# A change to a kernel

A Trainium2 kernel in raw Bass. Each change is traced through the code before it is run; then its result is given, and at the end why.

## The inputs

From the reference program:

~~~python
D_MODEL = 1024
BATCH = 1
SEQ = 256
DEPTH = 4
N_MIXERS = 3
N_A = (DEPTH + 2) // 3
N_B = (DEPTH + 1) // 3
N_C = DEPTH // 3
NORM_EPS = 1e-6
A_INNER = 2 * D_MODEL
A_HEADS = 4
A_DH = A_INNER // A_HEADS
A_CONV = 4
A_CHUNK = 64
A_IN_COLS = 2 * A_INNER + 2 * A_HEADS
B_HEADS = 16
B_DH = D_MODEL // B_HEADS
B_GROUPS = 4
B_QPG = B_HEADS // B_GROUPS
B_KV = B_GROUPS * B_DH
B_CMP_LEN = 32
B_CMP_STRIDE = 16
B_PHI_HIDDEN = 256
B_SEL_LEN = 64
B_TOPN = 16
B_N_LOCAL = 2
B_WINDOW = 512
B_SEL_QBLK = 32
B_IN_COLS = B_HEADS * B_DH + 6 * B_KV + 3 * B_HEADS
FORCE_SCORE = 1e9
C_PATTERNS = ((128, 1), (512, 4), (2048, 16))
C_HEADS = 16
C_DH = D_MODEL // C_HEADS
C_GROUP_W = C_HEADS * C_DH
C_IN_COLS = 3 * len(C_PATTERNS) * C_GROUP_W
BAND_QBLK = 128
F_HIDDEN = 2816
F_CONV = 3
kernel_name = 'hybrid_mlstm_nsa_dilated_convffn'
~~~

The reference program's inputs, by name, type and shape:

~~~text
x: float32 [1, 256, 1024]
norm_mix: float32 [4, 1024]
norm_ffn: float32 [4, 1024]
norm_final: float32 [1024]
a_w_in: float32 [2, 1024, 4104]
a_b_gate: float32 [2, 8]
a_conv_w: float32 [2, 4, 2048]
a_conv_b: float32 [2, 2048]
a_wq: float32 [2, 4, 512, 512]
a_wk: float32 [2, 4, 512, 512]
a_wv: float32 [2, 4, 512, 512]
a_gn: float32 [2, 2048]
a_skip: float32 [2, 2048]
a_w_out: float32 [2, 2048, 1024]
b_w_in: float32 [1, 1024, 2608]
b_b_gate: float32 [1, 48]
b_pe_k: float32 [1, 32, 64]
b_pe_v: float32 [1, 32, 64]
b_phik_w1: float32 [1, 2048, 256]
b_phik_b1: float32 [1, 256]
b_phik_w2: float32 [1, 256, 64]
b_phiv_w1: float32 [1, 2048, 256]
b_phiv_b1: float32 [1, 256]
b_phiv_w2: float32 [1, 256, 64]
b_w_out: float32 [1, 1024, 1024]
c_w_in: float32 [1, 1024, 9216]
c_w_out: float32 [1, 1024, 1024]
f_w_up: float32 [4, 1024, 5632]
f_conv_w: float32 [4, 3, 5632]
f_conv_b: float32 [4, 5632]
f_w_down: float32 [4, 2816, 1024]
~~~

## The kernel

This version passes the check below. Parts that the changes do not touch are left out, as marked.

~~~python
import concourse.bass as bass
from concourse import mybir
from contextlib import ExitStack
P = 128
T = 256
TT = T // P
D = 1024
KT = D // P
DEPTH = 4
EPS = 1e-6
NEG = -1e30
F_HIDDEN = 2816
FC = F_HIDDEN // 256
# ... lines 14 to 17 left out
A_TAPS = 4
A_TILES = A_INNER // P
A_HT = A_DH // P
# ... lines 21 to 23 left out
DH = D // B_HEADS
# ... lines 25 to 30 left out
C_QUADS = 4
# ... lines 32 to 36 left out
AHEAD = 2
fp32 = mybir.dt.float32
f32r = mybir.dt.float32r
ALU = mybir.AluOpType
# ... lines 41 to 48 stand in the diff
              decay_diff=A_HEADS, decay_exp=A_HEADS, decay_masked=A_HEADS, scores_made=A_HEADS,
# ... lines 50 to 67 stand in the diff
class Stage:
    def __init__(self, kind, layer, unit, base):
        self.kind, self.layer, self.unit, self.base = kind, layer, unit, base
    @property
    def first(self):
        return self.unit == 0
    @property
    def gain(self):
        return (self.layer % DEPTH) * KT + (self.layer // DEPTH) * DEPTH * KT
    def __getitem__(self, name):
        return self.base.get(name, 0)
def stages_of(plan):
    unit, base, out = 0, {}, []
# ... lines 81 to 86 left out
def build(nc, a, out, plan):
    STAGES, N_UNITS, TOTAL = stages_of(plan)
    ctx = ExitStack()
    with ctx:
        def sb(name, shape, dt=fp32):
            return ctx.enter_context(nc.sbuf_tensor(name, shape, dt))
        def sem(name):
            return ctx.enter_context(nc.semaphore(name))
        raw = [sb(f"raw{i}", [P, UNIT]) for i in range(RING)]
        w_hi = [sb(f"w_hi{i}", [P, UNIT], f32r) for i in range(RING)]
        w_lo = [sb(f"w_lo{i}", [P, UNIT], f32r) for i in range(RING)]
        h = sb("h", [P, TT, D])
# ... lines 99 to 105 stand in the diff
        ident = sb("ident", [P, P])
        key_first = sb("key_first", [P, P])
        zeros = sb("zeros", [P, 512])
        residue4 = sb("residue4", [4, P])
        residue16 = sb("residue16", [16, P])
        mask_c = sb("mask_c", [P, C_SCORES])
        mask_b = sb("mask_b", [P, 800])
        has_cmp = sb("has_cmp", [P, 1])
        zero_r = sb("zero_r", [P, 512], f32r)
# ... lines 115 to 121 left out
        prod = sb("prod", [P, 2, T])
        g_hi = sb("g_hi", [P, 2, T], f32r)
        g_lo = sb("g_lo", [P, 2, T], f32r)
        GATE, VAL = 4, 5
# ... lines 126 to 222 left out
        ps = ctx.enter_context(nc.psum_tensor("ps", [P, 8, 512], fp32))
        unit_loaded = [sem(f"unit_loaded{i}") for i in range(RING)]
        hi_ready = sem("hi_ready")
        lo_ready = sem("lo_ready")
        unit_used = sem("unit_used")
        x_loaded = sem("x_loaded")
# ... lines 229 to 231 left out
        masks_filled = sem("masks_filled")
# ... lines 233 to 243 left out
        cols_ready = sem("cols_ready")
# ... lines 245 to 264 left out
        S = {n: sem(n) for n in names}
# ... lines 266 to 269 left out
        def slot(u):
            return u % RING
        block = ctx.enter_context(nc.Block())
        @block.sync
        def _(sp):
            def load(u, src, passed=0):
                k = slot(u)
                if u >= RING or not isinstance(passed, int):
                    sp.wait_ge(lo_ready, passed + (u - RING + 1))
                dst = raw[k][:, :].rearrange("p (b n) -> p b n", n=src.shape[-1])
                sp.dma_start(dst, src).then_inc(unit_loaded[k], 16)
            def ffn(st):
                L, u = st.layer, st.unit
                def gate(i):
                    return up_w[L][:, :, bass.ds(i * 256, 256)]
                def val(i):
# ... lines 286 to 300 stand in the diff
                w_in = a["a_w_in"][j].rearrange("(kt p) n -> p kt n", p=P)
                w_out = a["a_w_out"][j].rearrange("(h c b p) n -> h c p b n", c=2, b=2, p=P)
                def inner(h, c, at):
# ... lines 304 to 306 left out
                def head(h, b, passed, more):
                    load(b, head_w("a_wv", h), passed)
                    load(b + 1, head_w("a_wq", h), passed)
                    load(b + 2, head_w("a_wk", h), passed)
# ... lines 311 to 321 left out
                with sp.Fori(1, A_HEADS - 1) as h:
                    head(h, u + 2, h * 9, True)
                head(A_HEADS - 1, u + 2 + 9 * (A_HEADS - 1), 0, False)
            def nsa(st):
                u = st.unit
                w_in = a["b_w_in"][0].rearrange("(kt p) n -> p kt n", p=P)
                w_out = a["b_w_out"][0].rearrange("(c b p) n -> c p b n", b=2, p=P)
                def kv(n):
                    return w_in[:, :, D + n * B_KV:D + (n + 1) * B_KV]
# ... lines 331 to 337 stand in the diff
                    sp.dma_start(b_w2[:, n, :, :], a[name][0].rearrange("(c p) n -> p c n", p=P)).then_inc(b_params_loaded, 16)
                order = [kv(0), kv(1), kv(2), phi("b_phik_w1", 0), phi("b_phik_w1", 1), kv(3),
                         phi("b_phiv_w1", 0), phi("b_phiv_w1", 1), kv(4), kv(5)]
                order += [w_in[:, :, 256 * g:256 * (g + 1)] for g in range(B_GROUPS)]
                order += [w_out[c] for c in range(4)]
                for n, src in enumerate(order):
                    load(u + n, src)
            def dilated(st):
                u = st.unit
# ... lines 347 to 366 left out
            for t in range(TT):
                sp.wait_ge(out_ready, t + 1)
                sp.dma_start(out[0, t * P:(t + 1) * P, :], hs[:, t, :]).then_inc(out_stored, 16)
            sp.wait_ge(out_stored, 16 * TT)
        @block.gpsimd
        def _(pool):
            pool.memset(ident[:, :], 0.0).then_inc(ident_ready, 1)
# ... lines 374 to 388 left out
            pool.wait_ge(masks_filled, 2)
            def keep(at, pattern, base, mult):
                pool.affine_select(out=at, in_=at, compare_op=ALU.is_ge, fill=NEG, base=base, pattern=pattern,
                                   channel_multiplier=mult).then_inc(masks_ready, 1)
# ... lines 393 to 397 left out
            keep(mask_b[:, T:T + 16], [[-16, 16]], -31, 1)
            keep(mask_b[:, 528:544], [[-16, 16]], P - 31, 1)
            keep(mask_b[:, 544:800].rearrange("p (g n) -> p g n", g=2), [[0, 2], [-1, P]], 0, 1)
# ... lines 401 to 411 stand in the diff
                with pool.Fori(0, A_HEADS) as h:
                    pool.wait_ge(S["decay_exp"], h + (st["decay_exp"] + 1))
                    for t in range(TT):
                        at = weights[:, t, t * P:(t + 1) * P]
                        ins = pool.tensor_tensor(at, at, key_first[:, :], ALU.mult)
# ... lines 417 to 419 left out
            for st in STAGES:
                if st.kind in ("norm", "last"):
# ... lines 422 to 425 left out
        def _(act):
            for t in range(TT):
                act.dma_start(h[:, t, :], a["x"][0, t * P:(t + 1) * P, :]).then_inc(x_loaded, 16)
            act.dma_start(final_gain[:, :], a["norm_final"].rearrange("(o n) -> o n", o=1).to_broadcast([P, D])).then_inc(gain_loaded, 16)
# ... lines 430 to 438 left out
            def split_high(u, passed=0):
                if u >= N_UNITS:
                    return
                k = slot(u)
                act.wait_ge(unit_loaded[k], passed * 16 // RING + 16 * (u // RING + 1))
# ... lines 444 to 459 stand in the diff
                    act.wait_ge(S["turned"], st["turned"] + kt // 2 + 1)
                    act.activation(hn_hi[:, kt, :], ps[:, 4 + kt // 2, (kt % 2) * T:(kt % 2 + 1) * T], ACT.Copy,
                                   scale=col(0, st.gain + kt)).then_inc(S["hn_hi_ready"], 1)
            def ffn(st):
                L, u = st.layer, st.unit
                act.preload_act_table(ACT.Silu)
                def last_tap(i, which, bank, tile):
                    acc = acc_gate if which == "gate" else acc_val
                    for n in range(2):
                        ins = act.activation(acc[:, n, :], ps[:, bank, n * T:(n + 1) * T], ACT.Identity,
# ... lines 470 to 497 stand in the diff
                act.activation(gate_hi[:, :, :], gate_pad[:, :, :], ACT.Copy).then_inc(S["gates_split"], 1)
                def conv_start(h, c, bank):
                    for n in range(2):
                        act.activation(xc[:, 2 * c + n, :], ps[:, bank, n * T:(n + 1) * T], ACT.Identity,
                                       scale=col(1, h * A_HT + (j * A_TAPS * A_TILES + 3 * A_TILES + 2 * c + n)),
                                       bias=col(2, h * A_HT + (j * A_TILES + 2 * c + n)))
                    act.activation(xm_hi[:, 2 * c:2 * c + 2, :], ps[:, bank, :], ACT.Copy).then_inc(S["xm_acc"], 1)
                def conv_end(h, c):
                    act.wait_ge(S["xm_taps"], h * 12 + (st["xm_taps"] + 6 * c + 6))
                    at = slice(2 * c, 2 * c + 2)
                    act.activation(xc[:, at, :], xc[:, at, :], ACT.Silu).then_inc(S["xc_ready"], 1)
                    act.wait_ge(S["xc_ready"], h * 2 + (st["xc_ready"] + c + 1))
                    act.activation(xc_hi[:, at, :], xc[:, at, :], ACT.Copy).then_inc(S["xc_hi_ready"], 1)
                def head(h, b, passed, more):
                    for n in range(A_HT):
                        ins = act.activation(skipped[:, n, :], xc[:, n, :], ACT.Copy,
                                             scale=col(2, h * A_HT + (4 * A_TILES + j * A_TILES + n)))
# ... lines 515 to 517 left out
                    act.activation(weights[:, 1, P:T], weights[:, 1, P:T], ACT.Exp, scale=-1.0).then_inc(S["decay_exp"], 1)
                    split_high(b + 2, passed)
                    act.wait_ge(unit_used, passed + (b + 1))
                    act.activation(v_s[:, :, :], ps[:, 4:6, :], ACT.Copy).then_inc(S["v_ready"], 1)
                    split_high(b + 3, passed)
                    act.wait_ge(unit_used, passed + (b + 2))
                    act.activation(q_t[:, :, :], ps[:, 6:8, :], ACT.Copy, scale=float(A_DH) ** -0.5).then_inc(S["q_ready"], 1)
# ... lines 525 to 537 left out
                    act.activation(y_hi[:, :, :], y_all[:, :, :], ACT.Copy).then_inc(S["y_hi_ready"], 1)
# ... lines 539 to 549 left out
                act.wait_ge(S["gate_rows"], st["gate_rows"] + 4)
                act.activation(expf[:, :], absf[:, :], ACT.Exp, scale=-1.0).then_inc(S["gate_acts"], 1)
                act.wait_ge(S["gate_acts"], st["gate_acts"] + 1)
                act.activation(logf[:, :], expf[:, :], ACT.Ln, bias=1.0).then_inc(S["gate_acts"], 1)
# ... lines 554 to 561 left out
                act.wait_ge(S["gates_spread"], st["gates_spread"] + 1)
                act.activation(floor_col[:, :, :], ps[:, 0, 8:16], ACT.Exp, scale=-1.0).then_inc(S["gate_cols"], 1)
                act.activation(top_all[:, :, :], ps[:, 6:8, :], ACT.Copy).then_inc(S["gate_cols"], 1)
                act.wait_ge(S["gate_cols"], st["gate_cols"] + 3)
# ... lines 566 to 568 left out
            def nsa(st):
                u = st.unit
                act.wait_ge(b_params_loaded, 64)
                act.activation(b_gate_hi[:, :, :], b_gate_raw[:, :, :], ACT.Copy).then_inc(S["b_gates_split"], 1)
# ... lines 573 to 578 left out
                ins.then_inc(S["b_cmp_copied"], 1)
# ... lines 580 to 618 left out
                for g in range(B_GROUPS):
                    act.wait_ge(unit_used, u + 11 + g)
                    act.activation(b_q[:, 2 * g:2 * g + 2, :], ps[:, (4, 5, 0, 1)[g], :], ACT.Copy,
                                   scale=float(DH) ** -0.5).then_inc(S["b_q_ready"], 1)
# ... lines 623 to 637 left out
                def turned(g, m):
                    act.wait_ge(S["b_turned"], g * B_PER + (m + 1))
                    act.activation(b_pt[:, m % 2, 0:512], ps[:, 3, :], ACT.Copy).then_inc(S["b_pt_act"], 1)
                with act.Fori(0, B_GROUPS) as g:
# ... lines 642 to 646 left out
                    act.activation(b_sgate[:, :], b_gates[:, bass.ds(g * B_PER, B_PER), :].rearrange("p h n -> p (h n)"),
                                   ACT.Copy).then_inc(S["b_staged"], 1)
                    exps(g, 0)
                    for m in range(B_PER):
# ... lines 651 to 653 left out
                        if m % 2:
                            act.wait_ge(S["b_out"], g * B_PER + (m + 1))
                            act.activation(b_o_hi[:, bass.ds(g * 2 + m // 2, 1), :].rearrange("p o t -> p (o t)"),
                                           ps[:, 6 + m // 2, 0:T], ACT.Copy).then_inc(S["b_o_hi"], 1)
                for c in range(4):
                    split_high(u + 16 + c)
            def dilated(st):
                u = st.unit
                act.preload_act_table(ACT.Exp)
                def evacuate(i, x, passed):
# ... lines 664 to 666 left out
                    if part == 0:
                        act.activation(c_v[:, g, :, :], ps[:, 2, :], ACT.Copy).then_inc(S["c_v_ready"], 1)
                    if part == 1:
                        act.activation(c_q[:, g, :, :], ps[:, 0, :], ACT.Copy, scale=float(DH) ** -0.5).then_inc(S["c_q_ready"], 1)
# ... lines 671 to 675 left out
                def turned(i, m):
                    act.wait_ge(S["c_turned"], i * 4 + (m + 1))
                    act.activation(c_pt[:, m % 2, 0:512], ps[:, 3, :], ACT.Copy)
                    act.activation(c_pt[:, m % 2, 1024:C_PT], ps[:, 5, 0:P], ACT.Copy).then_inc(S["c_pt_act"], 1)
                with act.Fori(0, C_QUADS) as i:
# ... lines 681 to 685 left out
                    for m in range(4):
# ... lines 687 to 689 left out
                        if m % 2:
                            act.wait_ge(S["c_out"], i * 4 + (m + 1))
                            act.activation(c_o_hi[:, bass.ds(i * 2 + m // 2, 1), :].rearrange("p o t -> p (o t)"),
                                           ps[:, 6 + m // 2, 0:T], ACT.Copy).then_inc(S["c_o_hi"], 1)
                for c in range(4):
                    split_high(u + 9 * C_QUADS + 2 + c)
            for u in range(AHEAD):
                split_high(u)
            for st in STAGES:
                if st.kind == "norm":
                    norm(st)
# ... lines 701 to 703 left out
                    dilated(st)
                if st.kind == "a":
                    mlstm(st)
# ... lines 707 to 713 stand in the diff
            dve.memset(mask_c[:, :], 0.0)
            dve.memset(mask_b[:, :], 0.0)
            dve.memset(has_cmp[:, :], 1.0).then_inc(masks_zeroed, 1)
# ... lines 717 to 719 left out
            for b in range(3):
                dve.wait_ge(rows_turned, b + 1)
                dve.tensor_copy(cols[:, b * 512:(b + 1) * 512], ps[:, b, :]).then_inc(cols_ready, 1)
            dve.wait_ge(residues_turned, 1)
            dve.wait_ge(masks_zeroed, 1)
            for n in range(2):
                dve.tensor_scalar(mask_c[:, (n + 1) * P:(n + 2) * P], ps[:, 3, n * P:(n + 1) * P], -1.0, -NEG, ALU.add, ALU.mult)
                for half_at in range(2):
                    at = C_T0 + (n + 1) * T + half_at * P
                    ins = dve.tensor_scalar(mask_c[:, at:at + P], ps[:, 3, n * P:(n + 1) * P], -1.0, -NEG, ALU.add, ALU.mult)
                ins.then_inc(masks_filled, 1)
            def split_low(u, passed=0):
                if u >= N_UNITS:
                    return
                k = slot(u)
# ... lines 735 to 762 stand in the diff
                L, u = st.layer, st.unit
                def earlier_taps(i, which, bank, tile):
                    dve.wait_ge(S[which + "_acc"], i + (st[which + "_acc"] + 1))
                    acc = acc_gate if which == "gate" else acc_val
                    for tap, back in ((1, 1), (0, 2)):
                        for n in range(2):
                            at = (4 if tap < 2 else 5) + 2 * L
                            dve.scalar_tensor_tensor(
                                out=acc[:, n, back:T], in0=ps[:, bank, n * T:(n + 1) * T - back],
                                scalar=col(at, i * 2 + (tap * 2 * F_TILES + tile + n)), in1=acc[:, n, back:T],
# ... lines 773 to 800 stand in the diff
                dve.memset(ones[:, :], 1.0)
                dve.memset(gate_pad[:, :, :], 0.0).then_inc(gates_zeroed, 1)
                dve.wait_ge(gates_zeroed, j + 1)
# ... lines 804 to 808 left out
                dve.wait_ge(S["gates_split"], st["gates_split"] + 1)
                dve.tensor_tensor(gate_lo[:, :, :], gate_pad[:, :, :], gate_hi[:, :, :].bitcast(fp32),
                                  ALU.subtract).then_inc(S["gates_split"], 1)
                dve.wait_ge(S["gates_made"], st["gates_made"] + 1)
                dve.tensor_scalar(log_i[:, :], ps[0:A_HEADS, 6, 0:T], gate_bias[:, j, 0:1], None, ALU.add).then_inc(S["gate_rows"], 1)
                dve.tensor_copy(cum_f[:, :], ps[32:32 + A_HEADS, 6, 0:T]).then_inc(S["gate_rows"], 1)
                dve.wait_ge(S["gate_rows"], rows_at + 2)
                dve.tensor_scalar(forget[:, :], cum_f[:, :], gate_bias[:, j, 1:2], None, ALU.add).then_inc(S["gate_rows"], 1)
                dve.wait_ge(S["gate_rows"], rows_at + 3)
                dve.scalar_tensor_tensor(out=absf[:, :], in0=forget[:, :], scalar=-1.0, in1=forget[:, :],
                                         op0=ALU.mult, op1=ALU.max).then_inc(S["gate_rows"], 1)
                dve.wait_ge(S["gate_acts"], st["gate_acts"] + 2)
                dve.scalar_tensor_tensor(out=forget[:, :], in0=forget[:, :], scalar=0.0, in1=logf[:, :],
                                         op0=ALU.min, op1=ALU.subtract).then_inc(S["gate_rows"], 1)
                dve.wait_ge(S["gate_rows"], rows_at + 5)
                dve.tensor_tensor_scan(cum_f[:, :], forget[:, :], zeros[0:A_HEADS, 0:T], 0.0, ALU.add, ALU.add).then_inc(S["gate_rows"], 1)
                dve.wait_ge(S["gate_rows"], rows_at + 6)
                dve.tensor_tensor(source[:, :], log_i[:, :], cum_f[:, :], ALU.subtract).then_inc(S["gate_rows"], 1)
                dve.wait_ge(S["gate_rows"], rows_at + 7)
                dve.tensor_tensor_scan(top[:, :], source[:, :], zeros[0:A_HEADS, 0:T], 0.0, ALU.max, ALU.max).then_inc(S["gate_rows"], 1)
                dve.wait_ge(S["gate_rows"], rows_at + 8)
                dve.tensor_tensor(stab[:, :], cum_f[:, :], top[:, :], ALU.add).then_inc(S["gate_rows"], 1)
                def conv(h, c, bank):
                    dve.wait_ge(S["xm_acc"], h * 2 + (st["xm_acc"] + c + 1))
                    dve.tensor_tensor(xm_lo[:, 2 * c:2 * c + 2, :], ps[:, bank, :].rearrange("p (n t) -> p n t", n=2),
                                      xm_hi[:, 2 * c:2 * c + 2, :].bitcast(fp32), ALU.subtract).then_inc(S["xm_lo_ready"], 1)
                    for back in range(1, A_TAPS):
# ... lines 836 to 838 left out
                        for n in range(2):
                            acc = xc[:, 2 * c + n, back:T]
                            dve.scalar_tensor_tensor(
                                out=acc, in0=ps[:, bank, n * T:(n + 1) * T - back],
                                scalar=col(1, h * A_HT + (j * A_TAPS * A_TILES + tap * A_TILES + 2 * c + n)), in1=acc,
                                op0=ALU.mult, op1=ALU.add).then_inc(S["xm_taps"], 1)
                def conv_low(h, c):
                    dve.wait_ge(S["xc_hi_ready"], h * 2 + (st["xc_hi_ready"] + c + 1))
                    at = slice(2 * c, 2 * c + 2)
                    dve.tensor_tensor(xc_lo[:, at, :], xc[:, at, :], xc_hi[:, at, :].bitcast(fp32),
                                      ALU.subtract).then_inc(S["xc_lo_ready"], 1)
                def normalise(h):
# ... lines 851 to 875 left out
                    dve.tensor_tensor(h_scale[:, :], den_rec[:, :], var_rs[:, :], ALU.mult).then_inc(scale_ready, 1)
# ... lines 877 to 881 left out
                def gate_output(h):
# ... lines 883 to 885 left out
                    for n in range(A_HT):
                        dve.scalar_tensor_tensor(out=y_all[:, n, :], in0=ps[:, 6 + n // 2, (n % 2) * T:(n % 2 + 1) * T],
                                                 scalar=col(2, h * A_HT + (2 * A_TILES + j * A_TILES + n)),
                                                 in1=o_gate[:, n, :], op0=ALU.mult, op1=ALU.mult).then_inc(S["y_steps"], 1)
# ... lines 890 to 934 left out
                dve.tensor_copy(source_col[:, :, :], ps[:, 0, 0:8].rearrange("p (t h) -> p t h", t=TT)).then_inc(S["gate_cols"], 1)
# ... lines 936 to 939 left out
            def nsa(st):
# ... lines 941 to 1013 left out
                def scale(g, m):
# ... lines 1015 to 1025 left out
                def turned(g, m):
# ... lines 1027 to 1029 left out
                with dve.Fori(0, B_GROUPS) as g:
# ... lines 1031 to 1033 left out
                    for m in range(B_PER):
# ... lines 1035 to 1039 left out
                        if m % 2:
                            dve.wait_ge(S["b_o_hi"], g * 2 + (m // 2 + 1))
                            pair = bass.ds(g * 2 + m // 2, 1)
                            dve.tensor_tensor(b_o_lo[:, pair, :].rearrange("p o t -> p (o t)"), ps[:, 6 + m // 2, 0:T],
                                              b_o_hi[:, pair, :].rearrange("p o t -> p (o t)").bitcast(fp32),
                                              ALU.subtract).then_inc(S["b_o_lo"], 1)
                for c in range(4):
                    split_low(u + 16 + c)
            def dilated(st):
                u = st.unit
                dve.wait_ge(masks_ready, 8)
                def mask(i, m):
# ... lines 1052 to 1059 left out
                    dve.tensor_scalar(c_nm[:, m % 2, :], c_mx[:, m % 2, :], -1.0, None, ALU.mult).then_inc(S["c_neg"], 1)
                def scale(i, m):
# ... lines 1062 to 1067 left out
                def turned(i, m):
                    dve.wait_ge(S["c_turned"], i * 4 + (m + 1))
                    dve.tensor_copy(c_pt[:, m % 2, 512:1024], ps[:, 4, :]).then_inc(S["c_pt_dve"], 1)
                with dve.Fori(0, C_QUADS) as i:
                    for x in range(9):
                        if x and x % 3 == 0:
                            dve.wait_ge(unit_used, i * 9 + (u + x))
                            dve.tensor_copy(c_k[:, x // 3 - 1, :, :], ps[:, 1, :].rearrange("p (n t) -> p n t", n=2)).then_inc(S["c_k_ready"], 1)
                        split_low(u + x + 2, i * 9)
                    dve.wait_ge(unit_used, i * 9 + (u + 9))
                    dve.tensor_copy(c_k[:, 2, :, :], ps[:, 1, :].rearrange("p (n t) -> p n t", n=2)).then_inc(S["c_k_ready"], 1)
                    mask(i, 0)
                    scale(i, 0)
                    for m in range(4):
# ... lines 1082 to 1086 left out
                        if m % 2:
                            dve.wait_ge(S["c_o_hi"], i * 2 + (m // 2 + 1))
                            pair = bass.ds(i * 2 + m // 2, 1)
                            dve.tensor_tensor(c_o_lo[:, pair, :].rearrange("p o t -> p (o t)"), ps[:, 6 + m // 2, 0:T],
                                              c_o_hi[:, pair, :].rearrange("p o t -> p (o t)").bitcast(fp32),
                                              ALU.subtract).then_inc(S["c_o_lo"], 1)
# ... lines 1093 to 1110 left out
        def _(pe):
            pe.wait_ge(ident_ready, 2)
            pe.wait_ge(rows_loaded, 16 * len(ROW_LOADS))
            for g in range(N_GROUPS):
                ins = pe.transpose(ps[:, g // 4, (g % 4) * P:(g % 4 + 1) * P], rows[:, g, :], ident[:, :])
# ... lines 1116 to 1119 left out
            pe.matmul(ps[:, 3, P:2 * P], residue16[:, :], residue16[:, :], start=True, stop=True).then_inc(residues_turned, 1)
            pe.wait_ge(zeros_ready, 2)
            def products(pairs, dst, start, stop):
                for n, (stationary, moving) in enumerate(pairs):
# ... lines 1124 to 1135 stand in the diff
                return ins
            def by_token(k, bank):
                wh = w_hi[k][:, :].rearrange("p (t n) -> p t n", t=KT)
                wl = w_lo[k][:, :].rearrange("p (t n) -> p t n", t=KT)
                for t in range(TT):
                    tok = slice(t * P, (t + 1) * P)
                    for kt in range(KT):
                        ins = products([(hn_hi[:, kt, tok], wh[:, kt, :]), (hn_hi[:, kt, tok], wl[:, kt, :]),
                                        (hn_lo[:, kt, tok], wh[:, kt, :])], ps[:, bank, t * 256:(t + 1) * 256], kt == 0, kt == KT - 1)
                return ins
            def clear_y():
                for b in range(4):
                    pe.matmul(ps[:, b, :], zero_r[:, 0:P], zero_r[:, :], start=True, stop=False, skip_group_check=True)
# ... lines 1149 to 1167 stand in the diff
                            ins.then_inc(S["turned"], 1)
            def ffn(st):
                L, u = st.layer, st.unit
                def gate_up(i, u, passed):
                    pe.wait_ge(lo_ready, passed + (u + 1))
                    pe.wait_ge(S["gate_taps"], i * 4 + st["gate_taps"])
                    up(slot(u), GATE).then_inc(unit_used, 1)
                def val_up(i, u, passed):
# ... lines 1176 to 1195 stand in the diff
                    pe.wait_ge(S["h_added"], st["h_added"])
                pe.wait_ge(S["hn_lo_ready"], st["hn_lo_ready"])
                pe.wait_ge(S["gates_split"], st["gates_split"] + 2)
                for kt in range(KT):
                    ins = products([(gate_hi[:, kt, :], hn_hi[:, kt, :]), (gate_hi[:, kt, :], hn_lo[:, kt, :]),
                                    (gate_lo[:, kt, :], hn_hi[:, kt, :])], ps[:, 6, 0:T], kt == 0, kt == KT - 1)
                ins.then_inc(S["gates_made"], 1)
                def x_m(b, passed, bank):
                    pe.wait_ge(lo_ready, passed + (b + 1))
                    up(slot(b), bank).then_inc(unit_used, 1)
                def head_up(k, bank, x_hi, x_lo):
                    wh = w_hi[k][:, :].rearrange("p (t n) -> p t n", t=A_HT)
                    wl = w_lo[k][:, :].rearrange("p (t n) -> p t n", t=A_HT)
                    for n in range(A_HT):
                        at = slice(n * P, (n + 1) * P)
# ... lines 1211 to 1215 left out
                def head(h, b, passed, more):
                    pe.wait_ge(lo_ready, passed + (b + 1))
# ... lines 1218 to 1221 left out
                    for t in range(TT):
                        tok = slice(t * P, (t + 1) * P)
# ... lines 1224 to 1227 left out
                    pe.wait_ge(lo_ready, passed + (b + 2))
                    pe.wait_ge(S["xc_lo_ready"], h * 2 + (st["xc_lo_ready"] + 2))
                    pe.wait_ge(S["y_steps"], h * 5 + st["y_steps"])
                    head_up(slot(b + 1), 6, xc_hi, xc_lo).then_inc(unit_used, 1)
                    pe.wait_ge(lo_ready, passed + (b + 3))
                    pe.wait_ge(S["v_ready"], h + (st["v_ready"] + 1))
                    head_up(slot(b + 2), 4, xc_hi, xc_lo).then_inc(unit_used, 1)
# ... lines 1235 to 1241 left out
                    pe.wait_ge(lo_ready, passed + (b + 4))
                    up(slot(b + 3), 5).then_inc(unit_used, 1)
                    pe.wait_ge(lo_ready, passed + (b + 5))
                    up(slot(b + 4), 4).then_inc(unit_used, 1)
# ... lines 1246 to 1269 left out
                    for c in range(2):
                        pe.wait_ge(lo_ready, passed + (b + 6 + c))
# ... lines 1272 to 1275 left out
                pe.wait_ge(S["gate_rows"], st["gate_rows"] + 9)
# ... lines 1277 to 1282 left out
                ins.then_inc(S["gates_spread"], 1)
                pe.wait_ge(S["gate_cols"], st["gate_cols"] + 3)
# ... lines 1285 to 1293 left out
            def nsa(st):
# ... lines 1295 to 1299 left out
                for t in range(TT):
                    tok = slice(t * P, (t + 1) * P)
# ... lines 1302 to 1489 left out
~~~

## The check

Each version is built for the chip and then run in the instruction-level simulator with its race detector on. The run must end, and the outputs must be finite and agree with the reference within bounds. A version can fail by a data race, a semaphore race, a deadlock, NaN or inf, wrong values, a read of memory that it has not written, or a refusal by the build. The simulator fills memory that was never written with NaN and refuses most reads of bytes that still belong to an earlier tile.

## Change 1, to the kernel above

~~~diff
--- before.py
+++ after.py
@@ -41,8 +41,8 @@
 ACT = mybir.ActivationFunctionType
 AX = mybir.AxisListType
 GAINS = {
-    "norm": dict(h_added=TT, ssq_ready=TT, rstd_ready=2 * TT, hs_ready=TT, turned=4, hn_hi_ready=KT, hn_lo_ready=KT),
-    "a": dict(gates_split=2, gates_made=1, gate_rows=9, gate_acts=2, gates_spread=1, gate_cols=3,
+    "norm": dict(h_added=2 * TT, ssq_ready=2 * TT, rstd_ready=3 * TT, hs_ready=TT, hs_act_ready=TT, turned=4, hn_hi_ready=KT, hn_lo_ready=KT),
+    "a": dict(y_banks=3, gates_split=2, gates_made=1, gate_rows=9, gate_acts=2, gates_spread=1, gate_cols=3,
               xm_acc=2 * A_HEADS, xm_lo_ready=2 * A_HEADS, xm_taps=12 * A_HEADS,
               xc_ready=2 * A_HEADS, xc_hi_ready=2 * A_HEADS, xc_lo_ready=2 * A_HEADS, skip_ready=A_HEADS,
               v_ready=A_HEADS, q_ready=A_HEADS, k_ready=A_HEADS,
@@ -50,18 +50,18 @@
               weights_ready=A_HEADS, o_ready=2 * A_HEADS, num_made=A_HEADS, head_stats=11 * A_HEADS,
               var_pow=A_HEADS, head_normed=A_HEADS, head_turned=A_HEADS, y_steps=5 * A_HEADS,
               y_hi_ready=A_HEADS, y_lo_ready=A_HEADS),
-    "b": dict(b_gates_made=1, b_gates_split=2, b_cmp_copied=2, b_flat_ready=2, b_flat_hi=2, b_flat_lo=2,
+    "b": dict(y_banks=3, b_gates_made=1, b_gates_split=2, b_cmp_copied=2, b_flat_ready=2, b_flat_hi=2, b_flat_lo=2,
               b_hidden_ready=2, b_cmp_made=2, b_cmp_ready=2, b_keys_ready=2, b_values_ready=2,
               b_q_ready=B_GROUPS, b_gate_steps=3, b_staged=B_GROUPS,
               b_scores=B_HEADS, b_added=B_HEADS, b_max=B_HEADS, b_neg=B_HEADS, b_exp=B_HEADS, b_rec=2 * B_HEADS,
               b_normed=B_HEADS, b_turned=B_HEADS, b_pt_act=B_HEADS, b_pt_dve=B_HEADS, b_out=B_HEADS,
               b_o_hi=B_HEADS // 2, b_o_lo=B_HEADS // 2),
-    "c": dict(c_v_ready=3 * C_QUADS, c_q_ready=3 * C_QUADS, c_k_ready=3 * C_QUADS,
+    "c": dict(y_banks=3, c_v_ready=3 * C_QUADS, c_q_ready=3 * C_QUADS, c_k_ready=3 * C_QUADS,
               c_scores=4 * C_QUADS, c_max=4 * C_QUADS, c_neg=4 * C_QUADS, c_exp=4 * C_QUADS, c_rec=4 * C_QUADS,
               c_normed=4 * C_QUADS, c_turned=4 * C_QUADS, c_pt_act=4 * C_QUADS, c_pt_dve=4 * C_QUADS,
               c_out=4 * C_QUADS, c_o_hi=2 * C_QUADS, c_o_lo=2 * C_QUADS),
-    "last": dict(h_added=TT, ssq_ready=TT, rstd_ready=2 * TT),
-    "ffn": dict(gate_acc=FC, val_acc=FC, gate_taps=4 * FC, val_taps=4 * FC,
+    "last": dict(h_added=2 * TT, ssq_ready=2 * TT, rstd_ready=3 * TT),
+    "ffn": dict(y_banks=3, gate_acc=FC, val_acc=FC, gate_taps=4 * FC, val_taps=4 * FC,
                 silu_ready=FC, prod_ready=FC, g_hi_ready=FC, g_lo_ready=FC),
 }
 UNITS = {"norm": 0, "last": 0, "a": 9 * A_HEADS, "b": 18, "c": 9 * C_QUADS + 4, "ffn": 3 * FC}
@@ -99,7 +99,8 @@
         hs = sb("hs", [P, TT, D])
         hn_hi = sb("hn_hi", [P, KT, T], f32r)
         hn_lo = sb("hn_lo", [P, KT, T], f32r)
-        ssq = sb("ssq", [P, TT])
+        ssq = sb("ssq", [P, TT, 2])
+        ssq_eps = sb("ssq_eps", [P, TT])
         mean_sq = sb("mean_sq", [P, TT])
         rstd = sb("rstd", [P, TT])
         half = sb("half", [P, TT])
@@ -286,15 +287,12 @@
                     return up_w[L][:, :, bass.ds(i * 256 + F_HIDDEN, 256)]
                 def down(i):
                     return down_w[L][bass.ds(i, 1)].rearrange("o p b n -> (o p) b n")
-                def body(i, passed):
-                    load(u + 1, val(i), passed)
-                    load(u + 2, gate(i + 1), passed)
-                    load(u + 3, down(i), passed)
                 load(u, gate(0))
-                body(0, 0)
-                with sp.Fori(1, FC - 1) as i:
-                    body(i, i * 3)
-                load(u + 3 * FC - 2, val(FC - 1))
+                load(u + 1, val(0))
+                with sp.Fori(0, FC - 1) as i:
+                    load(u + 2, gate(i + 1), i * 3)
+                    load(u + 3, val(i + 1), i * 3)
+                    load(u + 4, down(i), i * 3)
                 load(u + 3 * FC - 1, down(FC - 1))
             def mlstm(st):
                 j, u = st.layer // 3, st.unit
@@ -331,7 +329,7 @@
                 def phi(name, n):
                     return a[name][0][n * 1024:(n + 1) * 1024, :].rearrange("(kt p) n -> p kt n", p=P)
                 if st["h_added"]:
-                    sp.wait_ge(S["h_added"], st["h_added"] - TT)
+                    sp.wait_ge(S["h_added"], st["h_added"] - 2 * TT)
                 sp.dma_start(b_gate_raw[:, :, :], w_in[:, :, D + 6 * B_KV:]).then_inc(b_params_loaded, 16)
                 sp.dma_start(b_gate_bias[:, :], a["b_b_gate"][0].rearrange("(o n) -> o n", o=1).to_broadcast([P, 3 * B_HEADS])).then_inc(b_params_loaded, 16)
                 for n, name in enumerate(("b_phik_w2", "b_phiv_w2")):
@@ -401,11 +399,15 @@
             pool.affine_select(out=has_cmp[:, :], in_=has_cmp[:, :], compare_op=ALU.is_ge, fill=0.0, base=-31,
                                pattern=[[0, 1]], channel_multiplier=1).then_inc(masks_ready, 1)
             def norm(st):
+                at = st["rstd_ready"]
                 for t in range(TT):
-                    pool.wait_ge(S["ssq_ready"], st["ssq_ready"] + t + 1)
-                    pool.tensor_scalar(mean_sq[:, t:t + 1], ssq[:, t:t + 1], 1.0 / D, EPS,
-                                       ALU.mult, ALU.add).then_inc(S["rstd_ready"], 1)
-                    pool.wait_ge(S["rstd_ready"], st["rstd_ready"] + 2 * t + 1)
+                    pool.wait_ge(S["ssq_ready"], st["ssq_ready"] + 2 * t + 1)
+                    pool.tensor_scalar(ssq_eps[:, t:t + 1], ssq[:, t, 0:1], EPS * D, None, ALU.add).then_inc(S["rstd_ready"], 1)
+                    pool.wait_ge(S["rstd_ready"], at + 3 * t + 1)
+                    pool.wait_ge(S["ssq_ready"], st["ssq_ready"] + 2 * t + 2)
+                    pool.tensor_scalar(mean_sq[:, t:t + 1], ssq[:, t, 1:2], ssq_eps[:, t:t + 1], 1.0 / D,
+                                       ALU.add, ALU.mult).then_inc(S["rstd_ready"], 1)
+                    pool.wait_ge(S["rstd_ready"], at + 3 * t + 2)
                     pool.tensor_tensor(rstd[:, t:t + 1], mean_sq[:, t:t + 1], half[:, t:t + 1],
                                        ALU.pow).then_inc(S["rstd_ready"], 1)
             def mlstm(st):
@@ -444,16 +446,21 @@
                 if u >= RING or not isinstance(passed, int):
                     act.wait_ge(unit_used, passed + (u - RING + 1))
                 act.activation(w_hi[k][:, :], raw[k][:, :], ACT.Copy).then_inc(hi_ready, 1)
-            def square_sums(st):
+            def square_sums(st, scaled):
                 for t in range(TT):
-                    if st.first:
-                        act.wait_ge(x_loaded, 16 * TT)
-                    else:
-                        act.wait_ge(S["h_added"], st["h_added"] + t + 1)
-                    act.activation(hs[:, t, :], h[:, t, :], ACT.Square,
-                                   accum_out=ssq[:, t:t + 1]).then_inc(S["ssq_ready"], 1)
+                    for b in range(2):
+                        if st.first:
+                            act.wait_ge(x_loaded, 16 * TT)
+                        else:
+                            act.wait_ge(S["h_added"], st["h_added"] + 2 * t + b + 1)
+                        at = slice(b * 512, (b + 1) * 512)
+                        act.activation(hs[:, t, at], h[:, t, at], ACT.Square,
+                                       accum_out=ssq[:, t, b:b + 1]).then_inc(S["ssq_ready"], 1)
+                    if scaled:
+                        act.wait_ge(S["rstd_ready"], st["rstd_ready"] + 3 * t + 3)
+                        act.activation(hs[:, t, 512:], h[:, t, 512:], ACT.Copy, scale=rstd[:, t:t + 1]).then_inc(S["hs_act_ready"], 1)
             def norm(st):
-                square_sums(st)
+                square_sums(st, True)
                 if st.first:
                     act.wait_ge(cols_ready, 3)
                 for kt in range(KT):
@@ -470,28 +477,37 @@
                                              scale=col(5 + 2 * L, i * 2 + (tile + n)),
                                              bias=col(5 + 2 * L, i * 2 + (tile + n + 2 * F_TILES)))
                     ins.then_inc(S[which + "_acc"], 1)
-                def product_high(i, u, passed):
-                    act.wait_ge(unit_used, passed + (u + 2))
+                def activate(i, used):
+                    act.wait_ge(unit_used, used)
                     last_tap(i, "val", VAL, F_TILES)
                     act.wait_ge(S["gate_taps"], i * 4 + (st["gate_taps"] + 4))
                     act.activation(acc_gate[:, :, :], acc_gate[:, :, :], ACT.Silu).then_inc(S["silu_ready"], 1)
+                def product_high(i, to):
                     act.wait_ge(S["prod_ready"], i + (st["prod_ready"] + 1))
-                    act.activation(g_hi[:, :, :], prod[:, :, :], ACT.Copy).then_inc(S["g_hi_ready"], 1)
-                    split_high(u + 4, passed)
-                def body(i, u, passed):
-                    product_high(i, u, passed)
-                    split_high(u + 5, passed)
-                    act.wait_ge(unit_used, passed + (u + 3))
-                    last_tap(i + 1, "gate", GATE, 0)
-                    split_high(u + 6, passed)
+                    act.activation(to, prod[:, :, :], ACT.Copy).then_inc(S["g_hi_ready"], 1)
                 split_high(u + 2)
                 act.wait_ge(unit_used, u + 1)
                 last_tap(0, "gate", GATE, 0)
                 split_high(u + 3)
-                with act.Fori(0, FC - 2) as i:
-                    body(i, u, i * 3)
-                body(FC - 2, u + 3 * (FC - 2), 0)
-                product_high(FC - 1, u + 3 * (FC - 1), 0)
+                activate(0, u + 2)
+                split_high(u + 4)
+                product_high(0, g_hi[:, :, :])
+                act.wait_ge(unit_used, u + 3)
+                last_tap(1, "gate", GATE, 0)
+                split_high(u + 5)
+                with act.Fori(1, FC - 1) as i:
+                    activate(i, i * 3 + (u + 1))
+                    split_high(u + 3, i * 3)
+                    act.wait_ge(unit_used, i * 3 + (u + 2))
+                    product_high(i, g_hi[:, :, :])
+                    split_high(u + 4, i * 3)
+                    act.wait_ge(unit_used, i * 3 + (u + 3))
+                    last_tap(i + 1, "gate", GATE, 0)
+                    split_high(u + 5, i * 3)
+                activate(FC - 1, u + 3 * FC - 2)
+                product_high(FC - 1, hn_hi[:, 0:2, :])
+                split_high(u + 3 * FC)
+                split_high(u + 3 * FC + 1)
             def mlstm(st):
                 j, u = st.layer // 3, st.unit
                 act.wait_ge(gates_padded, j + 1)
@@ -707,7 +723,7 @@
                 if st.kind == "ffn":
                     ffn(st)
                 if st.kind == "last":
-                    square_sums(st)
+                    square_sums(st, False)
         @block.vector
         def _(dve):
             dve.memset(rows[:, :, :], 0.0).then_inc(rows_cleared, 1)
@@ -735,28 +751,31 @@
                 dve.wait_ge(hi_ready, passed + (u + 1))
                 dve.tensor_tensor(w_lo[k][:, :], raw[k][:, :], w_hi[k][:, :].bitcast(fp32),
                                   ALU.subtract).then_inc(lo_ready, 1)
-            def add_residual(st):
-                dve.wait_ge(unit_used, st.unit)
+            def add_residual(st, t):
+                for b in range(2):
+                    if 2 * t + b < 3:
+                        dve.wait_ge(S["y_banks"], st["y_banks"] - 3 + (2 * t + b + 1))
+                    else:
+                        dve.wait_ge(unit_used, st.unit)
+                    at = slice(b * 512, (b + 1) * 512)
+                    dve.tensor_tensor(h[:, t, at], ps[:, 2 * t + b, :], h[:, t, at], ALU.add).then_inc(S["h_added"], 1)
+            def norm(st):
                 for t in range(TT):
-                    dve.tensor_tensor(h[:, t, :], ps[:, 2 * t:2 * t + 2, :].rearrange("p b n -> p (b n)"),
-                                      h[:, t, :], ALU.add).then_inc(S["h_added"], 1)
-            def norm(st):
-                if not st.first:
-                    add_residual(st)
-                for t in range(TT):
-                    dve.wait_ge(S["rstd_ready"], st["rstd_ready"] + 2 * t + 2)
-                    dve.tensor_scalar(hs[:, t, :], h[:, t, :], rstd[:, t:t + 1], None,
+                    if not st.first:
+                        add_residual(st, t)
+                    dve.wait_ge(S["rstd_ready"], st["rstd_ready"] + 3 * t + 3)
+                    dve.tensor_scalar(hs[:, t, 0:512], h[:, t, 0:512], rstd[:, t:t + 1], None,
                                       ALU.mult).then_inc(S["hs_ready"], 1)
                 for kt in range(KT):
-                    dve.wait_ge(S["hn_hi_ready"], st["hn_hi_ready"] + 2 * (kt // 2) + 2)
+                    dve.wait_ge(S["hn_hi_ready"], st["hn_hi_ready"] + kt + 1)
                     dve.scalar_tensor_tensor(out=hn_lo[:, kt, :], in0=ps[:, 4 + kt // 2, (kt % 2) * T:(kt % 2 + 1) * T],
                                              scalar=col(0, st.gain + kt), in1=hn_hi[:, kt, :].bitcast(fp32),
                                              op0=ALU.mult, op1=ALU.subtract).then_inc(S["hn_lo_ready"], 1)
             def last(st):
-                add_residual(st)
                 dve.wait_ge(gain_loaded, 16)
                 for t in range(TT):
-                    dve.wait_ge(S["rstd_ready"], st["rstd_ready"] + 2 * t + 2)
+                    add_residual(st, t)
+                    dve.wait_ge(S["rstd_ready"], st["rstd_ready"] + 3 * t + 3)
                     dve.scalar_tensor_tensor(out=hs[:, t, :], in0=h[:, t, :], scalar=rstd[:, t:t + 1],
                                              in1=final_gain[:, :], op0=ALU.mult, op1=ALU.mult).then_inc(out_ready, 1)
             def ffn(st):
@@ -773,28 +792,34 @@
                                 op0=ALU.mult, op1=ALU.add).then_inc(S[which + "_taps"], 1)
                         if tap == 1:
                             dve.wait_ge(S[which + "_taps"], i * 4 + (st[which + "_taps"] + 2))
-                def multiply(i, u, passed):
+                def multiply(i):
                     earlier_taps(i, "val", VAL, F_TILES)
                     dve.wait_ge(S["silu_ready"], i + (st["silu_ready"] + 1))
                     dve.wait_ge(S["val_taps"], i * 4 + (st["val_taps"] + 4))
                     dve.tensor_tensor(prod[:, :, :], acc_gate[:, :, :], acc_val[:, :, :],
                                       ALU.mult).then_inc(S["prod_ready"], 1)
+                def product_low(i, high, to):
                     dve.wait_ge(S["g_hi_ready"], i + (st["g_hi_ready"] + 1))
-                    dve.tensor_tensor(g_lo[:, :, :], prod[:, :, :], g_hi[:, :, :].bitcast(fp32),
-                                      ALU.subtract).then_inc(S["g_lo_ready"], 1)
-                    split_low(u + 4, passed)
-                def body(i, u, passed):
-                    multiply(i, u, passed)
-                    split_low(u + 5, passed)
-                    earlier_taps(i + 1, "gate", GATE, 0)
-                    split_low(u + 6, passed)
+                    dve.tensor_tensor(to, prod[:, :, :], high.bitcast(fp32), ALU.subtract).then_inc(S["g_lo_ready"], 1)
                 split_low(u + 2)
                 earlier_taps(0, "gate", GATE, 0)
                 split_low(u + 3)
-                with dve.Fori(0, FC - 2) as i:
-                    body(i, u, i * 3)
-                body(FC - 2, u + 3 * (FC - 2), 0)
-                multiply(FC - 1, u + 3 * (FC - 1), 0)
+                multiply(0)
+                split_low(u + 4)
+                product_low(0, g_hi[:, :, :], g_lo[:, :, :])
+                earlier_taps(1, "gate", GATE, 0)
+                split_low(u + 5)
+                with dve.Fori(1, FC - 1) as i:
+                    multiply(i)
+                    split_low(u + 3, i * 3)
+                    product_low(i, g_hi[:, :, :], g_lo[:, :, :])
+                    split_low(u + 4, i * 3)
+                    earlier_taps(i + 1, "gate", GATE, 0)
+                    split_low(u + 5, i * 3)
+                multiply(FC - 1)
+                product_low(FC - 1, hn_hi[:, 0:2, :], hn_lo[:, 0:2, :])
+                split_low(u + 3 * FC)
+                split_low(u + 3 * FC + 1)
             def mlstm(st):
                 j, u = st.layer // 3, st.unit
                 rows_at = st["gate_rows"]
@@ -1124,12 +1149,14 @@
                     ins = pe.matmul(dst, stationary, moving, start=start and n == 0, stop=stop and n == len(pairs) - 1,
                                     skip_group_check=True)
                 return ins
-            def up(k, bank, x_hi=hn_hi, x_lo=hn_lo):
+            def up(k, bank, x_hi=hn_hi, x_lo=hn_lo, first=None):
                 wh = w_hi[k][:, :].rearrange("p (t n) -> p t n", t=KT)
                 wl = w_lo[k][:, :].rearrange("p (t n) -> p t n", t=KT)
                 for n in range(2):
                     at = slice(n * P, (n + 1) * P)
                     for kt in range(KT):
+                        if first is not None and n == 0:
+                            pe.wait_ge(S["hn_lo_ready"], first["hn_lo_ready"] + kt + 1)
                         ins = products([(wh[:, kt, at], x_hi[:, kt, :]), (wh[:, kt, at], x_lo[:, kt, :]),
                                         (wl[:, kt, at], x_hi[:, kt, :])],
                                        ps[:, bank, n * T:(n + 1) * T], kt == 0, kt == KT - 1)
@@ -1149,19 +1176,23 @@
             def down(k, x_hi, x_lo, stop):
                 wh = w_hi[k][:, :].rearrange("p (c n) -> p c n", c=2)
                 wl = w_lo[k][:, :].rearrange("p (c n) -> p c n", c=2)
-                for c in range(2):
-                    for t in range(TT):
-                        tok = slice(t * P, (t + 1) * P)
-                        for b in range(2):
-                            at = slice(b * 512, (b + 1) * 512)
+                for t in range(TT):
+                    for b in range(2):
+                        for c in range(2):
+                            tok, at = slice(t * P, (t + 1) * P), slice(b * 512, (b + 1) * 512)
                             ins = products([(x_hi[:, c, tok], wh[:, c, at]), (x_hi[:, c, tok], wl[:, c, at]),
                                             (x_lo[:, c, tok], wh[:, c, at])],
                                            ps[:, 2 * t + b, :], False, stop and c == 1)
+                        if stop and 2 * t + b < 3:
+                            ins.then_inc(S["y_banks"], 1)
                 return ins
             def norm(st):
                 for t in range(TT):
-                    pe.wait_ge(S["hs_ready"], st["hs_ready"] + t + 1)
                     for kt in range(KT):
+                        if kt == 0:
+                            pe.wait_ge(S["hs_ready"], st["hs_ready"] + t + 1)
+                        if kt == KT // 2:
+                            pe.wait_ge(S["hs_act_ready"], st["hs_act_ready"] + t + 1)
                         ins = pe.transpose(ps[:, 4 + kt // 2, (kt % 2) * T + t * P:(kt % 2) * T + (t + 1) * P],
                                            hs[:, t, kt * P:(kt + 1) * P], ident[:, :])
                         if t == TT - 1 and kt % 2 == 1:
@@ -1176,20 +1207,21 @@
                     pe.wait_ge(lo_ready, passed + (u + 1))
                     pe.wait_ge(S["val_taps"], i * 4 + st["val_taps"])
                     up(slot(u), VAL).then_inc(unit_used, 1)
-                def project(i, u, passed, stop):
+                def project(i, u, passed, high, low, stop):
                     pe.wait_ge(lo_ready, passed + (u + 1))
                     pe.wait_ge(S["g_lo_ready"], i + (st["g_lo_ready"] + 1))
-                    down(slot(u), g_hi, g_lo, stop).then_inc(unit_used, 1)
+                    down(slot(u), high, low, stop).then_inc(unit_used, 1)
                 pe.wait_ge(S["h_added"], st["h_added"])
                 clear_y()
-                pe.wait_ge(S["hn_lo_ready"], st["hn_lo_ready"])
-                gate_up(0, u, 0)
+                pe.wait_ge(lo_ready, u + 1)
+                up(slot(u), GATE, first=st).then_inc(unit_used, 1)
+                pe.wait_ge(lo_ready, u + 2)
+                up(slot(u + 1), VAL).then_inc(unit_used, 1)
                 with pe.Fori(0, FC - 1) as i:
-                    val_up(i, u + 1, i * 3)
                     gate_up(i + 1, u + 2, i * 3)
-                    project(i, u + 3, i * 3, False)
-                val_up(FC - 1, u + 3 * FC - 2, 0)
-                project(FC - 1, u + 3 * FC - 1, 0, True)
+                    val_up(i + 1, u + 3, i * 3)
+                    project(i, u + 4, i * 3, g_hi, g_lo, False)
+                project(FC - 1, u + 3 * FC - 1, 0, hn_hi, hn_lo, True)
             def mlstm(st):
                 u = st.unit
                 if st["h_added"]:
~~~

### Trace

1. The diff, hunk by hunk.
 - GAINS: `h_added`, `ssq_ready` and `rstd_ready` grow; `hs_act_ready` and `y_banks` are new.
 - Buffers: `ssq` becomes [P, TT, 2]; `ssq_eps` is added.
 - SP ffn: order becomes gate0, val0, then gate(i+1), val(i+1), down(i). SP nsa: `- 2 * TT`.
 - Pool norm: three steps per t.
 - ACT: `square_sums` works by halves and scales the upper half of `hs`; ffn is re-pipelined, with the last product put in `hn_hi[:, 0:2, :]`.
 - DVE: `add_residual` per bank on `y_banks`; the `hn_hi_ready` wait becomes per kt; ffn is re-pipelined.
 - PE: `up` gains `first`; `down` runs bank by bank and raises `y_banks`; norm waits on `hs_act_ready`; ffn is reordered.

2. Unit order. With FC = 11, SP loads u, u+1, then u+2+3i, u+3+3i, u+4+3i for i = 0..9, then u+32 = u + 3*FC - 1, giving 33 units. PE uses gate0 (u), val0 (u+1), then gate(i+1) at u+2+3i, val(i+1) at u+3+3i, down(i) at u+4+3i, then u+32. The orders match. The RING line is left out; a slot that is constant within a Fori advancing by 3 or 9 units, as in the base, fits RING = 3.

3. ACT loop counts. `unit_used` reaches u+3+3i after gate(i+1), u+4+3i after val(i+1) and u+5+3i after down(i). At ACT i = 1, `activate(i, i * 3 + (u + 1))` waits u+4, which is val1. The next wait, u+5, is down0, so `g_hi` is free. Then u+6 is gate2. At i = 9 the gate wait is u+30, which is gate10. `activate(FC - 1, u + 3 * FC - 2)` waits u+31, which is val10. All agree.

4. Could the reordered pipeline starve itself? gate1 needs `lo_ready` u+3 and four gate taps; both come from DVE before `multiply(0)`. val1 needs the four val taps of `multiply(0)`. down0 needs unit u+4, split before `product_low(0)`. In a middle trip, i = 1, val2 needs unit u+6, which is split after `multiply(1)`, and down1 needs u+7, split after `product_low(1)`. Inside the loop no cycle appears.

5. Reuse of `hn_hi[:, 0:2, :]` for the last product: val10 is the last `up` to read it. ACT waits u+31 (val10 complete) before it reaches `product_high(FC - 1, ...)`. DVE's write to `hn_lo` waits on `g_hi_ready`, which follows. The operand shapes are [P, 2, T] on both sides. This closes.

6. Residual by bank: `down` with `stop` raises `y_banks` for banks 0, 1, 2 and leaves bank 3 to `unit_used`. DVE waits `st["y_banks"] - 3 + (2 * t + b + 1)`, that is +1, +2, +3 over the preceding stage, then `st.unit`. PE is by then writing a different bank. The calls to `down` in the other mixers are left out, as is the list `names`; nothing printed contradicts either.

7. Norm arithmetic: (ssq1 + (ssq0 + EPS*D)) / D equals the old mean plus EPS. Counts per t are 3 for `rstd_ready` and 2 for `ssq_ready`, matching GAINS. `ssq_eps` is written by Pool before it is read, behind `at + 3 * t + 1`. Both `hs` halves are awaited by PE, at kt = 0 and at kt = 4.

8. Does the per-kt `hn_hi_ready` wait let two engines into one bank? Now `st["hn_hi_ready"] + kt + 1` lets DVE read `ps[:, 4, 0:T]` for kt = 0 while ACT reads `ps[:, 4, T:2T]` for kt = 1. The old `2 * (kt // 2) + 2` held DVE until ACT had left the bank. The Trainium skill's PSUM page says a ScalarE read and a VectorE read of one bank and quadrant collide even at disjoint columns. This is a hazard on the chip; whether the race detector reports two reads is not settled by the printed code.

9. The new wait in `up`. The call is `up(slot(u), GATE, first=st)` inside PE's `ffn(st)`, so `first` is the ffn Stage. The wait is `pe.wait_ge(S["hn_lo_ready"], first["hn_lo_ready"] + kt + 1)`. Is the ffn's base count taken before or after its own norm?
 - The removed line `pe.wait_ge(S["hn_lo_ready"], st["hn_lo_ready"])` was the ffn's only printed wait for its normalised input, and `mlstm` keeps the same form. It orders that input only if the base already includes the norm's KT = 8.
 - nsa's `st["h_added"] - 2 * TT` subtracts the preceding norm's gain to get the count before it, which says the same.
 - Norm's own offsets, such as `st["hn_hi_ready"] + kt + 1`, start from a base without its gain.
 So at an ffn with n norms behind it, `first["hn_lo_ready"]` is 8n.

10. Numbers: after the n norms DVE has raised `hn_lo_ready` exactly 8n times. At kt = 0 PE waits for 8n + 1. The only increments of `hn_lo_ready` are in DVE's norm; ffn's `product_low` raises `g_lo_ready` instead, although it may write `hn_lo`. The 8n + 1st increment belongs to the next norm, if there is one; "last" has no such gain.

11. Can DVE reach that norm without PE? DVE's ffn starts with `split_low(u + 2)`, then `earlier_taps(0, "gate", ...)` waits for `gate_acc`. ACT raises `gate_acc` only after `act.wait_ge(unit_used, u + 1)`, which is gate0. Gate0 is the very `up` that PE cannot start. PE waits on DVE, DVE on ACT, and ACT on PE.

12. A second fault sits behind it: even with a count counted from the norm's start, PE would begin writing bank 4 at kt = 0 while DVE still has kt = 1 to read from bank 4. It cannot be reached while the wait of step 10 is unsatisfied.

13. Weighing: the loops, ring counts, residual banks and norm arithmetic close. The wait for 8n + 1 cannot be met on any schedule that reaches an ffn. The shared-bank reads of step 8 come earlier in time but are schedule-dependent, and it is open whether the detector counts them. The forecast is a hang at gate0 of the first ffn: PE stands on `hn_lo_ready`, ACT on `unit_used`, DVE on `gate_acc`.

Verdict before the run: it deadlocks (chance of passing: 4 in 100).

### Result

The version failed with a data race.

~~~text
PsumBankConflict: PSUM bank conflict (core 0): DVE READ(ps) and the earlier Activation READ(ps) both use PSUM bank 4, partitions 0-31, and nothing orders them: the earlier instruction is Activation instruction #41 and engine DVE is only synchronized with Activation instructions through #40.
Prior Instruction I-883 : ACT Activation wait:S[turned]>=1 out=[dt.float32r@hn_hi_set+256:[[2048, 128], [1, 256]]] in=[dt.float32@ps_set+2304:[[4096, 128], [1, 256]], 0, dt.float32@cols_set+1:[[1536, 128], [1, 1]], 0] func=ActivationFunctionType.Copy  update:S[hn_hi_ready]++1
Current Instruction I-2566 : DVE TensorScalarPtr wait:S[hn_hi_ready]>=1 out=[dt.float32r@hn_lo_set:[[2048, 128], [1, 256]]] in=[dt.float32@ps_set+2048:[[4096, 128], [1, 256]], dt.float32@cols_set:[[1536, 128], [1, 1]], dt.float32@hn_hi_set:[[2048, 128], [1, 256]]] op0=AluOpType.mult reverse0=False op1=AluOpType.subtract reverse1=False apply_transpose=False is_tensor_scalar_addr=False is_scalar_tensor_tensor=True is_tensor_tensor_scan=False negate_second_output=False  update:S[hn_lo_ready]++1
~~~

## Trying a fix

Step 8 found it: the DVE reads bank 4 for kt = 0 after S[hn_hi_ready]>=1, from Activation #40, while Activation #41 reads bank 4 for kt = 1. The pairwise wait must return. Steps 9 to 12 name the related `up` wait, mended with it.

~~~diff
--- before.py
+++ after.py
@@ -768,5 +768,5 @@
                                       ALU.mult).then_inc(S["hs_ready"], 1)
                 for kt in range(KT):
-                    dve.wait_ge(S["hn_hi_ready"], st["hn_hi_ready"] + kt + 1)
+                    dve.wait_ge(S["hn_hi_ready"], st["hn_hi_ready"] + 2 * (kt // 2) + 2)
                     dve.scalar_tensor_tensor(out=hn_lo[:, kt, :], in0=ps[:, 4 + kt // 2, (kt % 2) * T:(kt % 2 + 1) * T],
                                              scalar=col(0, st.gain + kt), in1=hn_hi[:, kt, :].bitcast(fp32),
@@ -1157,5 +1157,5 @@
                     for kt in range(KT):
                         if first is not None and n == 0:
-                            pe.wait_ge(S["hn_lo_ready"], first["hn_lo_ready"] + kt + 1)
+                            pe.wait_ge(S["hn_lo_ready"], first["hn_lo_ready"] - KT + max(kt + 1, 2))
                         ins = products([(wh[:, kt, at], x_hi[:, kt, :]), (wh[:, kt, at], x_lo[:, kt, :]),
                                         (wl[:, kt, at], x_hi[:, kt, :])],
~~~

ACT finishes both reads of a bank before the DVE enters it. In `up`, subtracting KT starts the count at the preceding norm, and the floor of 2 keeps PE out of bank 4 until both DVE reads are done; bank 5 follows after all eight. The remaining risk is the likely exclusive base from `stages_of` and left-out users of the bank-wise `down`. The printed pipeline counts close, so passing is likely. Chance of passing: 88 in 100.

The patched version passed the check.

The pass confirms that the two edits together suffice; it does not prove the `up` hunk alone, and the patched version was not run on a chip. The patch cures the fault. It gives up the per-`kt` handoff from ACT to DVE for even `kt`, and holds PE's first product until both `kt` of bank 4 are done. Placing consecutive `kt` in different banks would not by itself make the per-`kt` wait safe: eight `kt` share banks 4 to 7, so ACT's later read of a bank would still be unordered against DVE's earlier one. The `up` edit rests on left-out lines of `stages_of`: that the ffn's base already includes the preceding norm's `KT` is inferred from the removed wait.

## Why change 1 failed

The deciding rule is in the Trainium skill's PSUM page: a ScalarE read and a VectorE read of one bank × quadrant collide, even at disjoint columns. Before the change, `2 * (kt // 2) + 2` made DVE wait for both ACT reads of a bank. A chip would be harmed if the reads overlap: the page records `PSUM_COLLISION` and wrong data for this pair.

The trace in hindsight. Step 8 found the exact pair but left open whether the race detector reports two reads. The check's list names data races without naming PSUM bank conflicts, so that doubt was fair on the printed text; the run settles it. Step 13 then ranked the pair below the hang as "schedule-dependent", and that ranking was wrong. The overlap in time depends on the schedule, but the missing order does not: the detector asks whether a semaphore orders the pair, and none does. The first norm also precedes the first ffn.

Steps 9 to 12 describe further faults that no run showed by themselves. The patched version subtracts `KT` and takes `max(kt + 1, 2)`, so it contains neither the unreachable count nor PE's early write to bank 4.

To carry over. When a wait that held one engine until another had left a PSUM bank is loosened to a per-half count, check every pair of accesses by two different engines among TensorE, ScalarE and VectorE to that bank and 32-partition quadrant, read against read and disjoint columns included. Count an unordered pair as a fault, however unlikely the overlap seems.
